# Transformer block: gated convolution mixer, causal attention, two feed-forward layers, norms

A Trainium2 kernel in Tile, and a series of changes to it. Each change is traced through the code, then its result is given.

The kernel runs a mixer, an attention layer and two feed-forward layers over 1024 tokens of width 1024, with RMS norms between them. The float32 operands of the matrix products are split into an F32R high and low part, and `mm3` adds three matmuls into one PSUM bank. Tiles come from shared tags: 14 slots of `h`, 23 of `s` and 8 PSUM banks; q, k, v and the attention outputs, but for the last pair of heads, pass through DRAM tiles. The emission order is set by a software clock: `after(n, fn)` emits `fn` when `tick` has advanced `n` times, and `feed` pulls units of matmul work from a generator in between. Tile derives the waits from that code order, so a read must be emitted after the write it needs.

## The inputs

The reference program's inputs, by name, type and shape:

~~~text
x: float32 [1, 1024, 1024]
even_norm_g: float32 [1, 1024]
even_w_in: float32 [1, 1024, 2048]
even_b_in: float32 [1, 2048]
even_v_ln_g: float32 [1, 512]
even_v_ln_b: float32 [1, 512]
even_w_s: float32 [1, 8, 128, 128]
even_b_s: float32 [1, 8, 128]
even_conv_w: float32 [1, 31, 512]
even_conv_b: float32 [1, 512]
even_conv_ln_g: float32 [1, 512]
even_conv_ln_b: float32 [1, 512]
even_w_out: float32 [1, 1024, 1024]
odd_norm_g: float32 [1, 1024]
odd_w_qkv: float32 [1, 1024, 3072]
odd_w_o: float32 [1, 1024, 1024]
ffn_norm_g: float32 [2, 1024]
ffn_w_up: float32 [2, 1024, 5632]
ffn_conv_w: float32 [2, 3, 5632]
ffn_conv_b: float32 [2, 5632]
ffn_w_down: float32 [2, 2816, 1024]
final_norm_g: float32 [1024]
~~~

## The kernel

This version passes the check below. Parts that the changes do not touch are left out, as marked.

~~~python
from collections import deque
from contextlib import ExitStack
import numpy as np
import concourse.bass as bass
import concourse.tile as tile
from concourse import mybir
from concourse.masks import make_identity
from concourse._compat import with_exitstack
F32 = mybir.dt.float32
F32R = mybir.dt.float32r
AF = mybir.ActivationFunctionType
ALU = mybir.AluOpType
P = 128
D = 1024
S = 1024
NT = S // P
KT = D // P
HALF = 512
DEPTH = 2
AW = 512
NC4 = AW // P
A_HEADS = 8
CONV_W = 31
HD = 64
D_FF = 2816
NPAIR = D_FF // P
EPS = 1e-6
NEG = -1e30
O_GROUPS = ((0, 1), (2, 3, 4), (5, 6, 7))
DMA_TAPS = (6, 10, 9, 7)
PE_TAPS = 12
PE_TAPS_AT = 2
DIAG_AT = 12
DMA_PACE = 3
DMA_STEPS = 8
NORM_POOL = 6
N_EXTRA = 4
N_EXTRA2 = 2
V_LAG = 9
V_LOW = 2
MIX_LAG = 8
W_AT = 6
W_DELAY = 6
U_AHEAD = 16
U_NEXT = 2
V_SLACK = 2.5
QKV_ORDER = (("v", 0), ("v", 1), ("kq", 0), ("kq", 1), ("kq", 2), ("kq", 3),
             ("kq", 4), ("kq", 5), ("kq", 6), ("kq", 7), ("v", 2), ("v", 3))
LEAD = 6
VLAG = 3
SET_AT = 11
LATE_SPLIT = 6
LATE_FIRST = 6
O_RATES = (0.25, 0.25, 0.3, 0.3, 0.3, 0.4, 0.4, 0.4)
H_TILES = 14
S_TILES = 23
NKP = NPAIR // 2
D_TAIL = 6
RAMP_AT = 56
W_SUMS_FROM = 4
W_SUMS_UP = 9
W_SUMS_AT = 20
START_AT = 8
N_PLAIN = 2
class Ticker:
# ... lines 66 to 69 left out
    def after(self, n, fn, late=0):
        self.due.setdefault(self.t + n, []).append((late, len(self.due), fn))
    def tick(self, n=1):
        for _ in range(n):
            self.t += 1
            for _, _, fn in sorted(self.due.pop(self.t, []), key=lambda e: e[0]):
                fn()
            for h in self.hooks:
                h()
    def until(self, cond):
        guard = 0
        while not cond():
            self.tick()
            guard += 1
            assert guard < 10000
# ... lines 85 to 101 left out
    def step(self, us):
        self.backlog = max(0.0, self.backlog - us)
@with_exitstack
def block_kernel(ctx, tc, io, out):
# ... lines 106 to 112 left out
    cpool = ctx.enter_context(tc.tile_pool(name="cpool", bufs=1))
    smpool = ctx.enter_context(tc.tile_pool(name="smpool", bufs=6))
    hpool = ctx.enter_context(tc.tile_pool(name="hpool", bufs=H_TILES))
    spool = ctx.enter_context(tc.tile_pool(name="spool", bufs=S_TILES))
    pspool = ctx.enter_context(
        tc.tile_pool(name="pspool", bufs=8, space=bass.MemoryType.PSUM))
    dpool = ctx.enter_context(
        tc.tile_pool(name="dpool", bufs=1, space=bass.MemoryType.DRAM))
# ... lines 121 to 124 left out
    def stile(shape=(P, D), dt=F32, name="s"):
        return spool.tile(list(shape), dt, tag="s", name=nm(name))
    def bank(name="ps"):
        return pspool.tile([P, HALF], F32, tag="ps", name=nm(name))
    def htile(shape=(P, 2, D), dt=F32R, name="h"):
        return hpool.tile(list(shape), dt, tag="h", name=nm(name))
    def hpair(shape, name):
        t = htile([P, 2, int(np.prod(shape[1:]))], name=name)
        if len(shape) == 2:
            return t[:, 0, :], t[:, 1, :]
        a, b = shape[1:]
        return tuple(t[:, z, :].rearrange("p (a b) -> p a b", a=a, b=b) for z in range(2))
    ident = cpool.tile([P, P], F32, tag="ident", name="ident")
    make_identity(nc, ident)
    mhalf = cpool.tile([P, 4], F32, tag="mhalf", name="mhalf")
    nc.gpsimd.memset(mhalf, -0.5)
    def param(key, shape, l=None):
        t = cpool.tile(list(shape), F32, tag=key, name=nm(key))
        nc.sync.dma_start(t, io[key] if l is None else io[key][l])
        return t
    def f32v(ap):
        return ap.bitcast(F32)
    def hi_of(hi, src):
        nc.scalar.copy(hi, src)
    def lo_of(lo, src, hi, eng=None):
        (eng or vec).tensor_tensor(lo, src, f32v(hi), op=ALU.subtract)
    def split(src, hi, lo, eng=None):
        hi_of(hi, src)
        lo_of(lo, src, hi, eng)
    class Weights:
        def __init__(self, groups):
# ... lines 156 to 162 left out
            self.lo_at = 1
        def fetch(self):
            if self.nf < len(self.items):
                raw = stile(name="wr")
                nc.sync.dma_start(raw, self.items[self.nf])
                self.nf += 1
                self.raws.append(raw)
        def split_next(self, now=False):
            if not self.raws:
                self.fetch()
# ... lines 173 to 176 left out
            hi_of(hi, raw)
            def low():
                lo_of(lo, raw, hi, self.lo_eng)
                self.fetch()
# ... lines 181 to 185 left out
        def take(self, spread, delay=0):
# ... lines 187 to 195 left out
            return ws
    def mm3(out_ap, st, mv, first, last):
        nc.tensor.matmul(out_ap, st[0], mv[0], start=first, stop=False)
        nc.tensor.matmul(out_ap, st[0], mv[1], start=False, stop=False)
        nc.tensor.matmul(out_ap, st[1], mv[0], start=False, stop=last)
    def col(i):
        return slice(i, i + 1)
    def inv_sqrt_seed(sm, v, y0):
        pool.tensor_tensor(sm[:, y0], sm[:, v], mhalf[:, :v.stop - v.start], op=ALU.pow)
# ... lines 205 to 220 left out
    def operand(name):
        return tuple(htile([P, 4, HALF], name=name + z) for z in "hl")
    class Normed:
        def __init__(self, raw=False, keep=None):
            self.blocks = {}
            self.done = [0, 0]
            self.raw = {} if raw else None
            self.keep = keep
        def block(self, t, b):
            if (t, b) not in self.blocks:
                self.blocks[(t, b)] = operand("hT")
            return self.blocks[(t, b)]
        def at(self, t):
            def pick(k, cs=slice(0, HALF)):
                hi, lo = self.block(t, k // 4)
                return hi[:, k % 4, cs], lo[:, k % 4, cs]
            return pick
        def wait(self, t):
            tk.until(lambda: self.done[t] == 4)
            return self.at(t)
# ... lines 241 to 243 left out
    def rms_start(x_t):
        xn = stile(name="xn")
        sm = smpool.tile([P, 8], F32, tag="sm", name=nm("sm"))
# ... lines 247 to 251 left out
        def root():
            inv_sqrt_newton(sm, col(1), col(2), col(3), col(4))
        return xn, sm, mean, root
    def rms_scale(xn, sm, x_t, gb, on_pool):
        if on_pool:
            nc.scalar.activation(xn, x_t, AF.Copy, scale=sm[:, 4:5])
            pool.tensor_tensor(xn, xn, gb, op=ALU.mult)
        else:
            vec.scalar_tensor_tensor(xn, x_t, sm[:, 4:5], gb,
                                           op0=ALU.mult, op1=ALU.mult)
    def norm_tile(i, x_t, gb, hT, on_pool, start=False, more=0):
        st = {}
        extra = N_EXTRA + more if on_pool else N_EXTRA2
        def a():
            st["xn"], st["sm"], st["mean"], st["root"] = rms_start(x_t)
# ... lines 267 to 303 left out
        after(5 + extra, e)
    def first_half(hT, ws, outs):
        for q in range(2):
            x = hT.wait_tile(2 * q + 1)
            cs = slice(q * 256, q * 256 + 256)
            for n, (wh, wl) in enumerate(ws):
                whv = wh.rearrange("p (k c) -> p k c", k=KT)
                wlv = wl.rearrange("p (k c) -> p k c", k=KT)
                if q == 0:
                    outs[(n, 0)] = bank("psu")
                for k in range(KT):
                    mm3(outs[(n, 0)][:, cs], (whv[:, k, :], wlv[:, k, :]),
                        x(k, cs), k == 0, k == KT - 1)
                    if k % 4 == 3:
                        yield
    def up_units(hT, ws, outs, done=None, early=False, halves=(0, 1)):
        if early:
            yield from first_half(hT, ws, outs)
            for n in range(len(ws)):
                after(1, lambda n=n: done(n, 0))
        for t in halves[1:] if early else halves:
            x = hT.wait(t)
            for n, (wh, wl) in enumerate(ws):
                whv = wh.rearrange("p (k c) -> p k c", k=KT)
                wlv = wl.rearrange("p (k c) -> p k c", k=KT)
                ps = bank("psu")
                outs[(n, t)] = ps
                for k in range(KT):
                    mm3(ps, (whv[:, k, :], wlv[:, k, :]), x(k), k == 0, k == KT - 1)
                    if k == KT - 1 and done is not None:
                        after(1, lambda n=n, t=t: done(n, t))
                    if k % 2 == 1:
                        yield
    def drive(gen):
        for _ in gen:
            tick()
    def down_units(acts, ws, xs, then=None, to=None, tiles=range(NT)):
        to = to or xs
        n = len(ws)
        for i in tiles:
            for t in range(2):
                sl = slice(t * HALF, (t + 1) * HALF)
                ps = bank("psd")
                for j in range(n):
                    ah, al = acts[j]
                    mm3(ps, (ah(i), al(i)), (ws[j][0][:, sl], ws[j][1][:, sl]),
                        j == 0, j == n - 1)
                    if j % 2 == 1 and j < n - 1:
                        yield
                after(1, lambda i=i, sl=sl, ps=ps: vec.tensor_tensor(
                    to[i][:, sl], ps, xs[i][:, sl], op=ALU.add))
                yield
            if then is not None:
                after(1, lambda i=i: then(i))
    def down_group(*args, **kw):
        drive(down_units(*args, **kw))
    def tok_view(hi, lo):
        return (lambda i: hi[:, i * P:(i + 1) * P], lambda i: lo[:, i * P:(i + 1) * P])
    def mix(x_src, hT, then, late):
# ... lines 363 to 366 left out
        sides = dpool.tile([NC4, P, S], F32, tag="sides", name="sides")
# ... lines 368 to 399 left out
        def queue_conv(c, h):
# ... lines 401 to 412 left out
            def dma_tap(j):
# ... lines 414 to 420 left out
                else:
                    nc.scalar.activation(t, h, AF.Copy, scale=cw[:, c, j:j + 1])
                def add():
                    if start:
                        nc.gpsimd.dma_start(sides[c], t)
                    else:
                        nc.gpsimd.dma_start(sides[c][:, s:], t[:, :S - s], accum_op=ALU.add)
                    if not dma_todo[c]:
                        after(1, close)
# ... lines 430 to 460 left out
        for c in range(NC4):
            outs, st = {}, {}
            def done(n, t, c=c, outs=outs, st=st):
                if n != 1:
                    return
                sl = slice(t * HALF, (t + 1) * HALF)
                if t == 0:
                    st["sig"], st["h"] = stile(name="sig"), stile(name="h")
                nc.scalar.activation(st["sig"][:, sl], outs[(1, t)], AF.Sigmoid,
                                     bias=b_in[:, 12 + c:13 + c])
                vec.scalar_tensor_tensor(
                    st["h"][:, sl], outs[(0, t)], b_in[:, 8 + c:9 + c], st["sig"][:, sl],
                    op0=ALU.add, op1=ALU.mult)
                if t == 1:
                    queue_conv(c, st["h"])
# ... lines 476 to 484 left out
        def v_chain(i, ps):
            e = i % 2
            if e == 0:
                v_pair["t"] = stile([P, 2, AW], name="vn")
                v_pair["sm"] = smpool.tile([P, 32], F32, tag="sm2", name=nm("sm2"), bufs=3)
# ... lines 490 to 529 left out
        for i in range(NT):
            if i == PE_TAPS_AT:
                pe_taps()
            x = hT.wait(i // 4)
            cs = slice((i % 4) * P, (i % 4 + 1) * P)
            ps = bank("psv")
# ... lines 536 to 595 left out
        for c in range(NC4):
            outs = {}
            def done(n, t, c=c, outs=outs):
                if t == 0:
                    us[c] = stile(name="u")
                sl = slice(t * HALF, (t + 1) * HALF)
                nc.scalar.activation(us[c][:, sl], outs[(0, t)], AF.Gelu_apprx_tanh,
                                     bias=b_in[:, c:c + 1])
                if t == 1:
                    mix_pair(c)
# ... lines 606 to 610 left out
        def yb_chain(t):
            yns = [None] * 4
            sm = smpool.tile([P, 48], F32, tag="sm4", name=nm("sm4"), bufs=1)
# ... lines 614 to 633 left out
            def rows(q):
                if q % 2 == 0:
                    st["yn"] = stile([P, 2, AW], name="yn")
                yns[q] = yn = st["yn"][:, q % 2, :]
                nc.scalar.activation(yn, st["ps"][q], AF.Identity,
                                     bias=sm[:, 32 + q:33 + q], scale=sm[:, 44 + q:45 + q])
# ... lines 640 to 670 left out
        def conv_finished():
            return not left[0] and not conv_todo
# ... lines 673 to 686 left out
        def yb_view(c):
            def pick(part):
                return lambda i: ybs[(i // 4, c // 2)][part][
                    :, c % 2, (i % 4) * P:(i % 4 + 1) * P]
            return pick(0), pick(1)
# ... lines 692 to 700 left out
    class DownOperands:
        A = {"a11": 0, "a12": 1, "a22": 2, "s2": 3, "s3": 4, "s4": 5, "s1": 6}
        B = {"t1": 0, "t3": 1, "t4": 2, "t2": 3}
        def __init__(self, l):
            self.a = dpool.tile([NKP, 7, P, HALF], F32, tag=f"act{l}", name=f"act{l}")
            self.t = dpool.tile([NKP, 4, P, HALF], F32, tag=f"wt{l}", name=f"wt{l}")
            self.w = io["w_down"][l]
            self.rows, self.raw = {}, {}
        def put(self, j, y):
            n = j // 2
            if j % 2 == 0:
                self.rows[n] = y
                nc.sync.dma_start(self.a[n, 0], y[:, 0:HALF])
                return
            a1, a2 = (t.rearrange("p (z c) -> p z c", z=2) for t in (self.rows.pop(n), y))
            self.store(self.a, n, 1, a2)
            def sums():
                pool.tensor_tensor(a2[:, 1, :], a1[:, 1, :], a2[:, 1, :], op=ALU.add)
                pool.tensor_tensor(a1[:, 1, :], a1[:, 0, :], a1[:, 1, :], op=ALU.subtract)
                pool.tensor_tensor(a1[:, 0, :], a2[:, 1, :], a1[:, 0, :], op=ALU.subtract)
                pool.tensor_tensor(a2[:, 0, :], a2[:, 0, :], a1[:, 0, :], op=ALU.subtract)
                after(1, lambda: (self.store(self.a, n, 3, a1), self.store(self.a, n, 5, a2)))
            after(4, sums)
# ... lines 724 to 731 left out
        def w_sums(self, n):
# ... lines 733 to 737 left out
            after(1, lambda: (self.store(self.t, n, 0, b1), self.store(self.t, n, 2, b2)))
        def load(self, a, b, n):
            t = stile([P, 2, HALF], name="ab")
            nc.sync.dma_start(t[:, 0, :], self.a[n, self.A[a]])
            if b in self.B:
                src = self.t[n, self.B[b]]
            else:
                k, h = 2 * n + int(b[1]) - 1, int(b[2]) - 1
                src = self.w[k * P:(k + 1) * P, h * HALF:(h + 1) * HALF]
            nc.sync.dma_start(t[:, 1, :], src)
            return t
    def up_phase(n_pairs, src, consumer, each=lambda j: None):
        raws = {}
        first = [[] for _ in range(N_PLAIN)]
        def fetch(j):
            if j < n_pairs:
                raws[j] = (stile(name="wr"), stile(name="wr"))
                for n, w in enumerate(src(j)):
                    nc.sync.dma_start(raws[j][n], w)
        def view(part):
            return part.rearrange("p (k c) -> p k c", k=4)
        def first_part(j):
# ... lines 760 to 774 left out
        def split_s(src, shape=(P, 2, HALF)):
# ... lines 776 to 778 left out
            return hi, lo
        def plan(j, lead, early=0):
            if j >= n_pairs:
                return
# ... lines 783 to 809 left out
            after(lead + 9, s4_parts)
        def product(ps, a, b, first, last):
            (ah, al), (bh, bl) = a, b
            ah, al = view(ah), view(al)
# ... lines 814 to 838 left out
        class Pair:
            def __init__(self, j, hT):
                self.hT, self.o, self.cv, self.sn = hT, prep[j], consumer(j), {}
            def part(self, key, e):
                return self.o[key][0][:, e, :], self.o[key][1][:, e, :]
            def snap(self, key):
# ... lines 845 to 881 left out
        def run(hT):
            tk.until(lambda: 1 in raws)
            for n in range(2):
                after(2 + 2 * n, lambda: first_part(1))
            after(10, lambda: fetch(2))
            gens, seen = [], [0]
            def as_they_come():
                while seen[0] < hT.done[1]:
                    after(3, lambda i=seen[0]: t_sums(hT, i))
                    seen[0] += 1
            tk.hooks.append(as_they_come)
            for j in range(N_PLAIN):
                gens.append(plain(j, hT))
                for _ in range(8):
                    next(gens[j])
                    tick()
            hT.wait(1)
            as_they_come()
            tk.hooks.remove(as_they_come)
            for n, m in enumerate((2, 1, 3, 4)):
                for i in range(4):
                    after(2 + (4 * n + i) * 3 // 2, lambda i=i, m=m: t_parts(i, m))
            plan(N_PLAIN, 16, 3)
            after(12, lambda: fetch(3))
            for gen in gens:
                drive(gen)
            for j in range(N_PLAIN, n_pairs):
                plan(j + 1, 14)
                after(4, lambda j=j: fetch(j + 2))
                each(j)
                p = Pair(j, hT)
                p.p12()
                while tails:
                    tails.popleft()()
                p.p6()
                p.p57()
                tails.extend((p.p4, p.p3))
            return tails
        return start, run
    def ffn_up(l, acts):
        fcw = param("fcw", [P, 2 * NPAIR, 3], l)
        fcb = param("fcb", [P, 2 * NPAIR], l)
        def base(y, c, m, sl):
            nc.scalar.activation(y[:, sl], c, AF.Identity, bias=fcb[:, m:m + 1],
                                 scale=fcw[:, m, 2:3])
        def taps(y, c, before, m, sl):
            for tap in (1, 0):
                s = 2 - tap
# ... lines 930 to 939 left out
        class Conv:
            def __init__(self, j):
                self.j, self.y, self.c, self.n = j, {}, {}, 0
            def put(self, n, t, c):
                if n not in self.y:
                    self.y[n] = stile(name="y")
                m = self.j + n * NPAIR
                self.c[(n, t)] = c
                base(self.y[n], c, m, halves[t])
                taps(self.y[n], c, self.c.get((n, 0)) if t else None, m, halves[t])
                self.n += 1
                if n == 0 and t == 1:
                    after(3, lambda: nc.scalar.activation(self.y[0], self.y[0], AF.Silu))
                if self.n == 4:
                    after(6, self.gate)
# ... lines 955 to 957 left out
        def src(j):
            return [io["w_up"][l, j + n * NPAIR].rearrange("p k c -> p (k c)")
                    for n in range(2)]
# ... lines 961 to 965 left out
        return up_phase(NPAIR, src, Conv, each)
    def ffn_down(l, acts, x_src, tails, then, late):
        ops, raws = {}, {}
        xs = {}
# ... lines 970 to 975 left out
        todo_f, todo_p = deque(steps), deque(steps)
        def part(q, n):
            raw = raws.pop((q, n)).rearrange("p z c -> p (z c)")
            if (q, n) in steps[-2:]:
                hi, lo = stile(dt=F32R, name="abh"), stile(dt=F32R, name="abl")
            else:
                hi, lo = hpair([P, D], "ab")
            hi_of(hi, raw)
            after(1, lambda: lo_of(lo, raw, hi))
            ops[(q, n)] = (hi, lo)
        def ahead(n_f, n_p, done):
            while todo_f and len(steps) - len(todo_f) < done + n_f:
                q, n = todo_f.popleft()
# ... lines 989 to 998 left out
        side.update({(1, 2 + 3 * i): (last_sums, W_SUMS_UP + i)
                     for i in range(NKP - W_SUMS_UP)})
        def one(q, n, i, ps, first, last):
            hi, lo = ops[(q, n)]
            c = slice(i * P, (i + 1) * P)
            for k, (a, b) in enumerate(((hi, hi), (hi, lo), (lo, hi))):
                nc.tensor.matmul(ps, a[:, c], b[:, HALF:D], start=first and k == 0,
                                 stop=last and k == 2, skip_group_check=True)
        def add(i, ps, blocks):
            for p, h in blocks:
                x = xs[4 * p + i][:, h * HALF:(h + 1) * HALF]
                vec.tensor_tensor(x, ps, x, op=ALU.add)
# ... lines 1011 to 1017 left out
        for q, (_, _, name, new, blocks) in enumerate(prods):
# ... lines 1019 to 1025 left out
            for m, (n, i) in enumerate(order):
# ... lines 1027 to 1042 left out
                if n == NKP - 1:
                    after(1, lambda i=i, ps=ps, to=blocks: add(i, ps, to))
                    if q in early:
                        after(2 + 3 * i, lambda t=early[q] + i: f.early(t, 1))
                    if q == 5:
                        after(3 + 3 * i, lambda i=i: f(i))
                    elif end:
                        after(1, lambda i=i: f(4 + i), 1)
        return xs
    class Attention:
        def __init__(self):
            def dram(name, shape):
                return dpool.tile(list(shape), F32, tag=name, name=name)
            self.k, self.q, self.v = (dram(z + "_dram", [KT, 2, P, S]) for z in "kqv")
            self.l_dram = dram("l_dram", [KT, 16, P])
            self.o_dram = dram("o_dram", [KT, P, S])
            self.sets = {}
            self.late_ready = False
            def src(j):
                kind, n = QKV_ORDER[j]
                ms = (KT + n, n) if kind == "kq" else (2 * KT + 2 * n, 2 * KT + 2 * n + 1)
                return [io["w_qkv"][m].rearrange("p k c -> p (k c)") for m in ms]
            def each(j):
                if j == N_PLAIN:
                    self.cos, self.sin = (stile(name=k) for k in ("cos", "sin"))
                    nc.sync.dma_start(self.cos, io["cos"])
                    nc.sync.dma_start(self.sin, io["sin"])
                if j == len(QKV_ORDER) - 2:
                    self.mask = stile(name="mask")
                    nc.sync.dma_start(self.mask, io["mask"])
                    after(SET_AT, lambda: self.load_set(0))
                    after(2, self.late_weights)
            self.start, self.products = up_phase(len(QKV_ORDER) - 1, src, self.heads, each)
            self.src = src
        def project(self, hT):
            self.hT = hT
            self.tails = self.products(hT)
        def late_weights(self):
            self.late_w = []
            def one(src):
                raw = stile(name="wr")
                nc.sync.dma_start(raw, src)
                def parts():
                    hi, lo = stile(dt=F32R, name="wh"), stile(dt=F32R, name="wl")
                    hi_of(hi, raw)
                    after(1, lambda: lo_of(lo, raw, hi))
                    self.late_w.append((hi, lo))
                after(4, parts)
            for n, w in enumerate(self.src(len(QKV_ORDER) - 1)):
                after(1 + 2 * n, lambda w=w: one(w))
        def late_block(self):
            raw = htile([P, 4, HALF], F32, "hr")
            nc.sync.dma_start(raw, self.hT.keep.rearrange("i p c -> p i c"))
            def parts():
                hi, lo = self.hT.blocks[(1, 0)] = operand("hT")
                v = raw.rearrange("p i (k t) -> p k i t", k=4)
                hv, lv = (z.rearrange("p k (i t) -> p k i t", i=4) for z in (hi, lo))
                def low():
                    for k in range(4):
                        lo_of(lv[:, k], v[:, k], hv[:, k])
                    self.late_ready = True
                for k in range(4):
                    hi_of(hv[:, k], v[:, k])
                after(1, low)
            after(LATE_SPLIT, parts)
        def late_units(self):
            j = len(QKV_ORDER) - 1
            outs, cv = {}, self.heads(j)
            for t in range(2):
                while t and not self.late_ready:
                    yield "wait"
                yield from up_units(self.hT, self.late_w, outs,
                                    lambda n, t: cv.put(n, t, outs[(n, t)]), halves=(t,))
        def heads(self, j):
            kind, m = QKV_ORDER[j]
            raw, seen = {}, [0, 0]
            att = self
            class Take:
                def put(self, n, t, c):
                    if not seen[n]:
                        raw[n] = stile(name="r" + kind)
                    nc.scalar.copy(raw[n][:, t * HALF:(t + 1) * HALF], c)
                    seen[n] += 1
                    if seen[n] == 2:
                        if kind == "kq":
                            att.rotate(raw[n], (att.q if n else att.k)[m])
                        else:
                            att.turn_v(raw[n], 2 * m + n)
            return Take()
        def rotate(self, raw, dst):
# ... lines 1133 to 1140 left out
            def m1():
                vec.tensor_tensor(raw, raw, self.cos, op=ALU.mult)
            def add():
                vec.tensor_tensor(raw, raw, st["sw"], op=ALU.add)
            def hi():
# ... lines 1146 to 1175 left out
            def store():
                for e in range(2):
                    nc.sync.dma_start(self.v[hp, e],
                                      f32v(v2[e].rearrange("p t c -> p (t c)")))
            after(2, lambda: half(0))
            after(4, lambda: half(1))
        def load_set(self, hp):
            if hp >= KT:
                return
            st = {}
            def load(t, z, src):
                nc.sync.dma_start(f32v(t[z * HD:(z + 1) * HD, :, :]),
                                  src.rearrange("(e p) s -> p e s", e=2))
            def first():
                st["q1"], st["k"] = htile([P, 2, S], name="q"), htile([P, 2, S], name="k")
                for z in range(2):
                    load(st["q1"], z, self.q[hp, 0])
                for z in range(2):
                    load(st["k"], z, self.k[hp, z])
            def second():
                q2, v = htile([P, 2, S], name="q"), htile([P, 2, S], name="v")
                for z in range(2):
                    load(q2, z, self.q[hp, 1])
                nc.sync.dma_start(f32v(v), self.v[hp].rearrange("e p s -> p e s"))
                self.sets[hp] = (st["k"], (st["q1"], q2),
                                 v.rearrange("p e (t c) -> p e t c", c=P))
            first()
            after(2, second)
        def run(self, x_dram, then, late):
            sets, mask = self.sets, self.mask
            o_dram, l_dram = self.o_dram, self.l_dram
            lsum = {}
            def scores(hp, e, qi, p):
                n = P * (qi + 1)
                if hp not in lsum:
                    lsum[hp] = smpool.tile([P, 16], F32, tag="lsum", name=nm("lsum"), bufs=2)
                sm = smpool.tile([P, 8], F32, tag="sma", name=nm("sma"))
                k, qs, _ = sets[hp]
                k, qs = k[:, e, :], [q[:, e, qi * P:(qi + 1) * P] for q in qs]
                pss = []
# ... lines 1216 to 1225 left out
                def top():
                    for a, w, ps in pss:
                        vec.tensor_tensor_reduce(
                            out=p[:, a:a + w], in0=ps[:, :w],
                            in1=mask[:, S - n + a:S - n + a + w],
                            op0=ALU.add, op1=ALU.min, scale=-0.125,
                            scalar=-0.125 * NEG if a == 0 else sm[:, 0:1],
                            accum_out=sm[:, 0:1] if a == 0 else sm[:, 1:2])
                def ex():
                    c = e * 8 + qi
                    m = 0 if n <= HALF else 1
                    nc.scalar.activation(p, p, AF.Exp, bias=sm[:, m:m + 1], scale=-1.0,
                                         accum_out=lsum[hp][:, c:c + 1])
                after(1, top, 1)
                after(2, ex, 2)
            JORDER = (3, 2, 0, 1)
            steps = [(hp, e, j, g) for hp in range(KT) for e in range(2) for j in JORDER
                     for g in range(j + 1)]
            first = {}
            for gi, (hp, e, j, g) in enumerate(steps):
                first.setdefault((hp, e, j), gi)
            s_at = {}
            for (hp, e, j), gi in first.items():
                s_at.setdefault(gi - LEAD, []).append((hp, e, j, 0))
                s_at.setdefault(gi - LEAD + 1, []).append((hp, e, j, 1))
            ptiles = {}
            def do_scores(hp, e, j, odd):
                n0, n1 = P * (2 * j + 1), P * (2 * j + 2)
                if not odd:
                    if n0 + n1 <= S:
                        t = stile(name="p")
                        ptiles[(hp, e, j)] = (t[:, :n0], t[:, n0:n0 + n1])
                    else:
                        ptiles[(hp, e, j)] = (stile(name="p")[:, :n0], None)
                elif ptiles[(hp, e, j)][1] is None:
                    ptiles[(hp, e, j)] = (ptiles[(hp, e, j)][0], stile(name="p")[:, :n1])
                scores(hp, e, 2 * j + odd, ptiles[(hp, e, j)][odd])
            diag = deque()
            def diag_tiles():
                for _ in range(VLAG):
                    tt = stile([P, 2, HALF], F32R, name="ttd")
                    pool.memset(f32v(tt[:, :, 0:P]), 0.0)
                    diag.append(tt)
# ... lines 1269 to 1271 left out
            def turn(hp, e, j, g):
# ... lines 1273 to 1278 left out
                else:
                    tt = stile([P, 2, HALF], F32R, name="tt")
                tts[(hp, e, j, g)] = tt
                c = 0
                for n, kb in enumerate(key_order(j, g)):
                    ks = slice(kb * P, (kb + 1) * P)
                    if kb == last:
                        c = P
                    else:
                        nc.tensor.transpose(pt[:, 256 * n:256 * n + P], pa[:, ks], ident)
                    nc.tensor.transpose(pt[:, 256 * n + P:256 * n + 256], pb[:, ks], ident)
                after(1, lambda: hi_of(tt[:, 0, c:], pt[:, c:]))
                after(2, lambda: lo_of(tt[:, 1, c:], pt[:, c:], tt[:, 0, c:]))
            def key_order(j, g):
                return (2 * g + 1, 2 * g) if g == j else (2 * g, 2 * g + 1)
            def value(hp, e, j, g):
                v2 = sets[hp][2][:, e]
                half = j // 2
                new = j in (3, 0) and g == 0
                if new:
                    pos[0] = bank("po")
                po = pos[0]
                c = slice((j % 2) * 256, (j % 2) * 256 + 256)
                tt = tts.pop((hp, e, j, g))
                last = 2 * j + 1
                for n, kb in enumerate(key_order(j, g)):
                    for z in range(2):
                        nc.tensor.matmul(po[:, c], v2[:, kb, :],
                                         tt[:, z, 256 * n:256 * n + 256],
                                         start=(g == 0 and n == 0 and z == 0),
                                         stop=(g == j and n == 1 and z == 1))
                if j in (2, 1) and g == j:
                    if hp not in outs_o:
                        outs_o[hp] = [stile(name="o") for _ in range(2)]
                    def ev():
                        for z in range(2):
                            o = outs_o[hp][z][e * HD:(e + 1) * HD,
                                              half * HALF:(half + 1) * HALF]
                            nc.scalar.copy(o, po[z * HD:(z + 1) * HD, :])
                        if e == 1 and j == 1:
                            finish_pair(hp)
                    after(1, ev)
            def finish_pair(hp):
# ... lines 1322 to 1331 left out
                def c():
                    st["row"] = smpool.tile([16, P], F32, tag="lrow", name=nm("lrow"), bufs=1)
# ... lines 1334 to 1336 left out
                    st["r"] = r = stile(name="r")
                    for e in range(2):
                        src = l_dram[hp, 8 * e:8 * e + 8, :].rearrange("a b -> (a b)")
                        nc.sync.dma_start(r[e * HD:(e + 1) * HD, :], src.partition_broadcast(HD))
                def f():
                    eng.tensor_tensor(o, o, st["r"], op=ALU.mult)
                    if hp < KT - 1:
                        nc.sync.dma_start(o_dram[hp], o)
                        if hp == O_GROUPS[0][-1]:
                            after(4, lambda: group(0))
                    else:
                        o_split(hp, o)
                after(1, a)
                after(4, b)
                after(5, c)
                after(6, d)
                after(13, f)
            o_acts, w_o = {}, {}
            def o_split(hp, o):
                oh, ol = hpair([P, S], "o")
                split(o, oh, ol, pool if hp < KT - 1 else None)
                after(3 if hp < KT - 1 else 1,
                      lambda: o_acts.update({hp: tok_view(oh, ol)}))
            def fetch(hp, w):
                t = stile(name="wr" if w else "ot")
                nc.sync.dma_start(t, io["w_o"][hp * P:(hp + 1) * P, :] if w else o_dram[hp])
                def parts():
                    if not w:
                        o_split(hp, t)
                        return
                    hi, lo = hpair([P, D], "w")
                    hi_of(hi, t)
                    after(1, lambda: lo_of(lo, t, hi))
                    w_o[hp] = (hi, lo)
                after(6, parts)
            def group(n, pace=3):
                todo = [(k, w) for k in O_GROUPS[n] for w in (True, False)
                        if w or k < KT - 1]
                for m, (k, w) in enumerate(todo):
                    after(1 + pace * m, lambda k=k, w=w: fetch(k, w))
            def ready(ks):
                return all(k in o_acts and k in w_o for k in ks)
            def x_load(xs, i):
                xs[i] = stile(name="x")
                nc.sync.dma_start(xs[i], x_dram[i * P:(i + 1) * P, :])
            def units():
                yield from self.late_units()
                for n, ks in enumerate(O_GROUPS[:-1]):
                    while not ready(ks):
                        yield "wait"
                    xs = {}
                    for i in range(2):
                        x_load(xs, i)
                    def store(i, xs=xs):
                        nc.sync.dma_start(x_dram[i * P:(i + 1) * P, :], xs.pop(i))
                    for i in range(NT):
                        if i + 2 < NT:
                            x_load(xs, i + 2)
                        yield from down_units([o_acts[k] for k in ks], [w_o[k] for k in ks],
                                              xs, store, tiles=[i])
                    after(1, lambda n=n: group(n + 1, 3 if n else 2))
            fill = units()
            state = {"done": 0, "want": 0.0, "end": False}
            def feed(n):
                state["want"] += n
                while state["done"] < state["want"] and not state["end"]:
                    got = next(fill, "end")
                    if got == "end":
                        state["end"] = True
                    elif got == "wait":
                        state["want"] = state["done"]
                        break
                    state["done"] += 1
            diag_tiles()
            while self.tails:
                self.tails.popleft()()
            self.late_block()
            for _ in range(LATE_FIRST):
                feed(1)
                tick()
            for gi in range(-LEAD, 0):
                for a in s_at.get(gi, ()):
                    do_scores(*a)
                feed(1)
                tick(2)
            for gi, step in enumerate(steps):
                hp = step[0]
                if gi % 20 == 0:
                    after(2 * VLAG + 2, lambda hp=hp: self.load_set(hp + 1))
                for a in s_at.get(gi, ()):
                    do_scores(*a)
                feed(O_RATES[hp] / 2)
                tick()
                turn(*step)
                feed(O_RATES[hp] / 2)
                if gi >= VLAG:
                    value(*steps[gi - VLAG])
                tick()
            for step in steps[-VLAG:]:
                feed(1)
                tick(2)
                value(*step)
            while not state["end"]:
                feed(1)
                tick()
            xn = {}
            for i in range(3):
                x_load(xn, i)
            ks = O_GROUPS[-1]
            tk.until(lambda: ready(ks))
            late()
            f = then(xn)
            for i in range(NT):
                if i + 3 < NT:
                    x_load(xn, i + 3)
                down_group([o_acts[k] for k in ks], [w_o[k] for k in ks], xn, f, tiles=[i])
            return xn
    def rows(w, ks):
        return [w[k * P:(k + 1) * P, :] for k in ks]
    def mix_groups():
        w_in = [io["w_in"][m].rearrange("p k c -> p (k c)") for m in range(16)]
        g = [[w_in[8 + c], w_in[12 + c]] for c in range(NC4)]
        g += [[io["w_v"][k] for k in range(4)]]
        g += [[w_in[c]] for c in range(NC4)]
        return g + [rows(io["w_out"], ks) for ks in ((0, 1), (2, 3), (4, 5, 6, 7))]
    gain_row = {"mix": 0, "attn": 1, "ffn0": 2, "ffn1": 3}
    x_drams = {ph: dpool.tile([S, D], F32, tag=f"x_{ph}", name=f"x_{ph}")
               for ph in ("ffn0", "attn", "ffn1")}
    def norm_into(ph):
        gb = load_gain(gain_row[ph])
        hT = Normed(True, dpool.tile([4, P, HALF], F32, tag="keep", name="keep")
                    if ph == "attn" else None)
        def then(xs):
            def f(i):
                norm_tile(i, xs[i], gb, hT, i < NORM_POOL, more=2 * (ph == "ffn1"))
                nc.sync.dma_start(x_drams[ph][i * P:(i + 1) * P, :], xs[i])
            return f
        return hT, then
    def final(xs):
        gb = load_gain(4)
        st = {}
        def square(i, h):
            if i not in st:
                st[i] = stile(name="xn"), smpool.tile([P, 8], F32, tag="smf",
# ... lines 1481 to 1488 left out
        def f(i):
            xn, sm = st[i]
            x_t = xs[i]
            def mean():
                vec.scalar_tensor_tensor(sm[:, 1:2], sm[:, 0:1], 1.0 / D, sm[:, 6:7],
                                         op0=ALU.mult, op1=ALU.add)
                inv_sqrt_seed(sm, col(1), col(2))
            def fin():
                inv_sqrt_newton(sm, col(1), col(2), col(3), col(4))
                for t in range(2):
                    sl = slice(t * HALF, (t + 1) * HALF)
                    vec.scalar_tensor_tensor(xn[:, sl], x_t[:, sl], sm[:, 4:5], gb[:, sl],
                                             op0=ALU.mult, op1=ALU.mult)
                    nc.sync.dma_start(out[i * P:(i + 1) * P, sl], xn[:, sl])
            square(i, 0)
            after(1, mean, 1)
            after(2, fin, 1)
# ... lines 1506 to 1533 left out
        def __init__(self, ph):
            self.ph = ph
        def then(self, xs):
            self.hT, mk = norm_into(self.ph)
            return mk(xs)
# ... lines 1539 to 1579 left out
    def chan(v):
        return v.reshape(-1, P).T
# ... lines 1582 to 1606 left out
def kernel(**inputs):
# ... lines 1608 to 1613 left out
    for name, a in named.items():
        a = np.ascontiguousarray(a)
        arrays[f"in_{name}_dram"] = a
        io[name] = nc.dram_tensor(f"in_{name}_dram", a.shape, mybir.dt.from_np(a.dtype),
                                  kind="ExternalInput").ap()
    out = nc.dram_tensor("out_0_dram", (S, D), F32, kind="ExternalOutput").ap()
# ... lines 1620 to 1624 left out
~~~

## The check

Each version is built for the chip and then run in the instruction-level simulator with its race detector on. The run must end, and the outputs must be finite and agree with the reference within bounds. A version can fail by a data race (a PSUM bank conflict among them), a semaphore race, a deadlock, NaN or inf, wrong values, a read of memory that it has not written, or a refusal by the build. The simulator fills memory that was never written with NaN and refuses most reads of bytes that still belong to an earlier tile. Tile gives a tile its slot at its first write; tiles of one tag take their slots in the order in which the code first writes them, while other ready work may be reordered; a deadlock over slots is found when the kernel is built.

## Change 1, to the kernel above

~~~diff
--- before.py
+++ after.py
@@ -316,12 +316,12 @@
                         x(k, cs), k == 0, k == KT - 1)
                     if k % 4 == 3:
                         yield
-    def up_units(hT, ws, outs, done=None, early=False, halves=(0, 1)):
+    def up_units(hT, ws, outs, done=None, early=False):
         if early:
             yield from first_half(hT, ws, outs)
             for n in range(len(ws)):
                 after(1, lambda n=n: done(n, 0))
-        for t in halves[1:] if early else halves:
+        for t in range(1 if early else 0, 2):
             x = hT.wait(t)
             for n, (wh, wl) in enumerate(ws):
                 whv = wh.rearrange("p (k c) -> p k c", k=KT)
@@ -1097,22 +1097,15 @@
                 hi, lo = self.hT.blocks[(1, 0)] = operand("hT")
                 v = raw.rearrange("p i (k t) -> p k i t", k=4)
                 hv, lv = (z.rearrange("p k (i t) -> p k i t", i=4) for z in (hi, lo))
-                def low():
-                    for k in range(4):
-                        lo_of(lv[:, k], v[:, k], hv[:, k])
-                    self.late_ready = True
                 for k in range(4):
-                    hi_of(hv[:, k], v[:, k])
-                after(1, low)
+                    after(2 * k + 1, lambda k=k: hi_of(hv[:, k], v[:, k]))
+                    after(2 * k + 2, lambda k=k: lo_of(lv[:, k], v[:, k], hv[:, k]))
             after(LATE_SPLIT, parts)
         def late_units(self):
             j = len(QKV_ORDER) - 1
             outs, cv = {}, self.heads(j)
-            for t in range(2):
-                while t and not self.late_ready:
-                    yield "wait"
-                yield from up_units(self.hT, self.late_w, outs,
-                                    lambda n, t: cv.put(n, t, outs[(n, t)]), halves=(t,))
+            yield from up_units(self.hT, self.late_w, outs,
+                                lambda n, t: cv.put(n, t, outs[(n, t)]))
         def heads(self, j):
             kind, m = QKV_ORDER[j]
             raw, seen = {}, [0, 0]
~~~

`late_units` now makes one `up_units` call without the `late_ready` wait, and `late_block` spreads its `hi_of` and `lo_of` calls over eight ticks. Two things are to be checked: whether `hT.blocks[(1, 0)]` is replaced before the second half looks it up, and whether each `hv[:, k]` and `lv[:, k]` is written in code order before the matmuls that read that `k`.

Call T the tick at which `run` calls `self.late_block()`. `after(LATE_SPLIT, parts)` runs `parts` at T+6, and its first line stores the new operand under `(1, 0)`; `pick` calls `self.block(t, k // 4)` at each use. `up_units` yields at every odd `k`, so the first half of the two late weights is eight units. Six are fed at T to T+5, and the lead-in loop, with `feed(1)` and `tick(2)`, feeds the seventh at T+6 and the eighth at T+8. Unit 9, the first of the second half, comes at T+10, four ticks after the replacement, so the lookup finds the new operand.

The writes now fall at T+7+2k for `hi_of` and T+8+2k for `lo_of`. Unit 9 reads k = 0 and 1, written by T+10. Unit 10, at T+12, reads k = 2 and 3. `hv[:, 3]` is written at T+13 and `lv[:, 3]` at T+14.

The matmuls for k = 3 therefore precede both writes in code order, and nothing makes them wait. The slot was taken at the write of k = 0, so those bytes still belong to an earlier `h` tile, and the simulator refuses the read. A chip would multiply stale data.

Verdict: it reads memory that it has not written, or goes out of bounds.

Result: the version read memory that it had not written, or went out of bounds.

~~~text
RuntimeError: Attempt to read data for sbuf tensor hTh_1363_9664 (id: 1051) accessed memory that's potentially conflicting with
  - t3h_1106_8125 (line 130, id: 839)
~~~

## Change 2, to the kernel above

~~~diff
--- before.py
+++ after.py
@@ -46,12 +46,16 @@
 V_SLACK = 2.5
 QKV_ORDER = (("v", 0), ("v", 1), ("kq", 0), ("kq", 1), ("kq", 2), ("kq", 3),
              ("kq", 4), ("kq", 5), ("kq", 6), ("kq", 7), ("v", 2), ("v", 3))
-LEAD = 6
-VLAG = 3
+LEAD = 7
+VLAG = 4
 SET_AT = 11
+O_PACE = 5
+O_LAST_AT = 18
+O_OPEN = 6
+S_STEPS = ((3, 0, 0), (3, 1, 1), (2, 0, 4), (2, 1, 5), (0, 0, 7), (0, 1, 8), (1, 0, 8), (1, 1, 9))
 LATE_SPLIT = 6
 LATE_FIRST = 6
-O_RATES = (0.25, 0.25, 0.3, 0.3, 0.3, 0.4, 0.4, 0.4)
+O_RATES = (0.25, 0.25, 0.35, 0.35, 0.35, 0.4, 0.4, 0.4)
 H_TILES = 14
 S_TILES = 23
 NKP = NPAIR // 2
@@ -1237,17 +1241,15 @@
                     nc.scalar.activation(p, p, AF.Exp, bias=sm[:, m:m + 1], scale=-1.0,
                                          accum_out=lsum[hp][:, c:c + 1])
                 after(1, top, 1)
-                after(2, ex, 2)
+                after(5, ex, 2)
             JORDER = (3, 2, 0, 1)
             steps = [(hp, e, j, g) for hp in range(KT) for e in range(2) for j in JORDER
                      for g in range(j + 1)]
-            first = {}
-            for gi, (hp, e, j, g) in enumerate(steps):
-                first.setdefault((hp, e, j), gi)
             s_at = {}
-            for (hp, e, j), gi in first.items():
-                s_at.setdefault(gi - LEAD, []).append((hp, e, j, 0))
-                s_at.setdefault(gi - LEAD + 1, []).append((hp, e, j, 1))
+            for head in range(2 * KT):
+                for j, odd, at in S_STEPS:
+                    s_at.setdefault(10 * head + at - LEAD, []).append(
+                        (head // 2, head % 2, j, odd))
             ptiles = {}
             def do_scores(hp, e, j, odd):
                 n0, n1 = P * (2 * j + 1), P * (2 * j + 2)
@@ -1288,7 +1290,7 @@
                         nc.tensor.transpose(pt[:, 256 * n:256 * n + P], pa[:, ks], ident)
                     nc.tensor.transpose(pt[:, 256 * n + P:256 * n + 256], pb[:, ks], ident)
                 after(1, lambda: hi_of(tt[:, 0, c:], pt[:, c:]))
-                after(2, lambda: lo_of(tt[:, 1, c:], pt[:, c:], tt[:, 0, c:]))
+                after(3, lambda: lo_of(tt[:, 1, c:], pt[:, c:], tt[:, 0, c:]))
             def key_order(j, g):
                 return (2 * g + 1, 2 * g) if g == j else (2 * g, 2 * g + 1)
             def value(hp, e, j, g):
@@ -1343,7 +1345,7 @@
                     if hp < KT - 1:
                         nc.sync.dma_start(o_dram[hp], o)
                         if hp == O_GROUPS[0][-1]:
-                            after(4, lambda: group(0))
+                            after(4, lambda: group(O_GROUPS[0]))
                     else:
                         o_split(hp, o)
                 after(1, a)
@@ -1367,13 +1369,11 @@
                     hi, lo = hpair([P, D], "w")
                     hi_of(hi, t)
                     after(1, lambda: lo_of(lo, t, hi))
-                    w_o[hp] = (hi, lo)
-                after(6, parts)
-            def group(n, pace=3):
-                todo = [(k, w) for k in O_GROUPS[n] for w in (True, False)
-                        if w or k < KT - 1]
-                for m, (k, w) in enumerate(todo):
-                    after(1 + pace * m, lambda k=k, w=w: fetch(k, w))
+                    after(2, lambda: w_o.update({hp: (hi, lo)}))
+                after(12, parts)
+            def group(ks):
+                for m, (k, w) in enumerate((k, w) for k in ks for w in (True, False)):
+                    after(1 + O_PACE * m, lambda k=k, w=w: fetch(k, w))
             def ready(ks):
                 return all(k in o_acts and k in w_o for k in ks)
             def x_load(xs, i):
@@ -1394,7 +1394,10 @@
                             x_load(xs, i + 2)
                         yield from down_units([o_acts[k] for k in ks], [w_o[k] for k in ks],
                                               xs, store, tiles=[i])
-                    after(1, lambda n=n: group(n + 1, 3 if n else 2))
+                    if n < len(O_GROUPS) - 2:
+                        after(1, lambda n=n: group(O_GROUPS[n + 1]))
+                    else:
+                        after(1, lambda: fetch(KT - 1, True))
             fill = units()
             state = {"done": 0, "want": 0.0, "end": False}
             def feed(n):
@@ -1421,6 +1424,8 @@
                 tick(2)
             for gi, step in enumerate(steps):
                 hp = step[0]
+                if gi == len(steps) - O_LAST_AT:
+                    group(O_GROUPS[-1][:-1])
                 if gi % 20 == 0:
                     after(2 * VLAG + 2, lambda hp=hp: self.load_set(hp + 1))
                 for a in s_at.get(gi, ()):
@@ -1443,13 +1448,36 @@
             for i in range(3):
                 x_load(xn, i)
             ks = O_GROUPS[-1]
+            n = len(ks) - 1
+            tk.until(lambda: ready(ks[:n]))
+            banks = [(i, t) for i in range(NT) for t in range(2)]
+            ps = {}
+            def part(b, js):
+                i, t = b
+                sl = slice(t * HALF, (t + 1) * HALF)
+                if b not in ps:
+                    ps[b] = bank("psd")
+                for j in js:
+                    (ah, al), w = o_acts[ks[j]], w_o[ks[j]]
+                    mm3(ps[b], (ah(i), al(i)), [z[:, sl] for z in w], j == 0, j == n)
+                    if j % 2 == 1 or j == n:
+                        tick()
+            for b in banks[:O_OPEN]:
+                part(b, range(n))
             tk.until(lambda: ready(ks))
             late()
             f = then(xn)
-            for i in range(NT):
-                if i + 3 < NT:
+            for m, b in enumerate(banks):
+                i, t = b
+                if t == 0 and i + 3 < NT:
                     x_load(xn, i + 3)
-                down_group([o_acts[k] for k in ks], [w_o[k] for k in ks], xn, f, tiles=[i])
+                part(b, (n,) if m < O_OPEN else range(n + 1))
+                def add(b=b):
+                    x = xn[b[0]][:, b[1] * HALF:(b[1] + 1) * HALF]
+                    vec.tensor_tensor(x, ps[b], x, op=ALU.add)
+                after(1, add)
+                if t:
+                    after(1, lambda i=i: f(i))
             return xn
     def rows(w, ks):
         return [w[k * P:(k + 1) * P, :] for k in ks]
~~~

The change retimes attention's scores and output projection, fetches the last group's early operands sooner, and opens `O_OPEN` accumulations before its last operand is ready. Two things are to be checked: whether every `fetch` of an `o_dram` row follows, in code order, the store of that row by `finish_pair`, and whether the open `psd` banks leave `pspool` enough slots for later writers.

`steps` has 8 × 20 = 160 entries, so `gi == len(steps) - O_LAST_AT` is step 142. Count ticks from its start, two per step. `group` walks rows 5 and 6, weight before row, at `1 + O_PACE * m`: ticks 1, 6, 11 and 16. Thus `o_dram[5]` is loaded at tick 6 and `o_dram[6]` at tick 16.

Row 5 ends at step 119 and is stored in step 130, in time. Row 6 ends at step 139. With `VLAG = 4`, `value` handles that step in step 143, after tick 3; `after(1, ev)` fires at tick 4 and calls `finish_pair(6)`. Its `after(13, f)` puts `nc.sync.dma_start(o_dram[hp], o)` at tick 17. The load is one tick ahead of the store in code order, so Tile makes the store follow the load, and the load reads 128 × 1024 unwritten elements.

The open `psd` banks number six of eight in `pspool`, and are opened only after the step loop. Two stay free for other writers until `part` finishes the six, in the order they were opened, and each `add` then frees one, so no circle shows in the printed lines. Row 6 arrives as NaN; a chip would project whatever that DRAM held.

Verdict: it produces NaN or inf.

Result: the version produced NaN or inf.

~~~text
NonfiniteError: o_dram_7542 has 131072 nan elements, 100%
~~~

## Change 3, to the kernel above

~~~diff
--- before.py
+++ after.py
@@ -48,9 +48,8 @@
              ("kq", 4), ("kq", 5), ("kq", 6), ("kq", 7), ("v", 2), ("v", 3))
 LEAD = 6
 VLAG = 3
-SET_AT = 11
+SET_AT = 6
 LATE_SPLIT = 6
-LATE_FIRST = 6
 O_RATES = (0.25, 0.25, 0.3, 0.3, 0.3, 0.4, 0.4, 0.4)
 H_TILES = 14
 S_TILES = 23
@@ -316,12 +315,12 @@
                         x(k, cs), k == 0, k == KT - 1)
                     if k % 4 == 3:
                         yield
-    def up_units(hT, ws, outs, done=None, early=False, halves=(0, 1)):
+    def up_units(hT, ws, outs, done=None, early=False):
         if early:
             yield from first_half(hT, ws, outs)
             for n in range(len(ws)):
                 after(1, lambda n=n: done(n, 0))
-        for t in halves[1:] if early else halves:
+        for t in range(1 if early else 0, 2):
             x = hT.wait(t)
             for n, (wh, wl) in enumerate(ws):
                 whv = wh.rearrange("p (k c) -> p k c", k=KT)
@@ -1057,7 +1056,6 @@
             self.l_dram = dram("l_dram", [KT, 16, P])
             self.o_dram = dram("o_dram", [KT, P, S])
             self.sets = {}
-            self.late_ready = False
             def src(j):
                 kind, n = QKV_ORDER[j]
                 ms = (KT + n, n) if kind == "kq" else (2 * KT + 2 * n, 2 * KT + 2 * n + 1)
@@ -1071,7 +1069,7 @@
                     self.mask = stile(name="mask")
                     nc.sync.dma_start(self.mask, io["mask"])
                     after(SET_AT, lambda: self.load_set(0))
-                    after(2, self.late_weights)
+                    after(SET_AT + 4, self.late_weights)
             self.start, self.products = up_phase(len(QKV_ORDER) - 1, src, self.heads, each)
             self.src = src
         def project(self, hT):
@@ -1097,22 +1095,15 @@
                 hi, lo = self.hT.blocks[(1, 0)] = operand("hT")
                 v = raw.rearrange("p i (k t) -> p k i t", k=4)
                 hv, lv = (z.rearrange("p k (i t) -> p k i t", i=4) for z in (hi, lo))
-                def low():
-                    for k in range(4):
-                        lo_of(lv[:, k], v[:, k], hv[:, k])
-                    self.late_ready = True
                 for k in range(4):
-                    hi_of(hv[:, k], v[:, k])
-                after(1, low)
+                    after(2 * k + 1, lambda k=k: hi_of(hv[:, k], v[:, k]))
+                    after(2 * k + 2, lambda k=k: lo_of(lv[:, k], v[:, k], hv[:, k]))
             after(LATE_SPLIT, parts)
         def late_units(self):
             j = len(QKV_ORDER) - 1
             outs, cv = {}, self.heads(j)
-            for t in range(2):
-                while t and not self.late_ready:
-                    yield "wait"
-                yield from up_units(self.hT, self.late_w, outs,
-                                    lambda n, t: cv.put(n, t, outs[(n, t)]), halves=(t,))
+            yield from up_units(self.hT, self.late_w, outs,
+                                lambda n, t: cv.put(n, t, outs[(n, t)]))
         def heads(self, j):
             kind, m = QKV_ORDER[j]
             raw, seen = {}, [0, 0]
@@ -1182,25 +1173,18 @@
         def load_set(self, hp):
             if hp >= KT:
                 return
-            st = {}
+            k, q1, q2, v = (htile([P, 2, S], name=z) for z in ("k", "q", "q", "v"))
             def load(t, z, src):
                 nc.sync.dma_start(f32v(t[z * HD:(z + 1) * HD, :, :]),
                                   src.rearrange("(e p) s -> p e s", e=2))
-            def first():
-                st["q1"], st["k"] = htile([P, 2, S], name="q"), htile([P, 2, S], name="k")
-                for z in range(2):
-                    load(st["q1"], z, self.q[hp, 0])
-                for z in range(2):
-                    load(st["k"], z, self.k[hp, z])
-            def second():
-                q2, v = htile([P, 2, S], name="q"), htile([P, 2, S], name="v")
-                for z in range(2):
-                    load(q2, z, self.q[hp, 1])
-                nc.sync.dma_start(f32v(v), self.v[hp].rearrange("e p s -> p e s"))
-                self.sets[hp] = (st["k"], (st["q1"], q2),
-                                 v.rearrange("p e (t c) -> p e t c", c=P))
-            first()
-            after(2, second)
+            for z in range(2):
+                load(q1, z, self.q[hp, 0])
+            for z in range(2):
+                load(k, z, self.k[hp, z])
+            for z in range(2):
+                load(q2, z, self.q[hp, 1])
+            nc.sync.dma_start(f32v(v), self.v[hp].rearrange("e p s -> p e s"))
+            self.sets[hp] = k, (q1, q2), v.rearrange("p e (t c) -> p e t c", c=P)
         def run(self, x_dram, then, late):
             sets, mask = self.sets, self.mask
             o_dram, l_dram = self.o_dram, self.l_dram
@@ -1407,22 +1391,22 @@
                         state["want"] = state["done"]
                         break
                     state["done"] += 1
+            tails = self.tails
             diag_tiles()
-            while self.tails:
-                self.tails.popleft()()
-            self.late_block()
-            for _ in range(LATE_FIRST):
-                feed(1)
-                tick()
             for gi in range(-LEAD, 0):
                 for a in s_at.get(gi, ()):
                     do_scores(*a)
-                feed(1)
-                tick(2)
+                if tails:
+                    tails.popleft()()
+                    if not tails:
+                        self.late_block()
+                else:
+                    feed(2)
+                    tick(2)
             for gi, step in enumerate(steps):
                 hp = step[0]
                 if gi % 20 == 0:
-                    after(2 * VLAG + 2, lambda hp=hp: self.load_set(hp + 1))
+                    after(2 * VLAG + 2 if hp else 2, lambda hp=hp: self.load_set(hp + 1))
                 for a in s_at.get(gi, ()):
                     do_scores(*a)
                 feed(O_RATES[hp] / 2)
~~~

The change interleaves `tails` with the lead-in scores, loads each set at once and earlier, delays `late_weights`, and spreads the split in `late_block` without `late_ready`. Two things are to be checked: whether the `h` tiles of `load_set` and `late_block` get slots without a circular wait, and whether `hv[:, k]` and `lv[:, k]` are written before second-half matmuls read them.

`tails` holds two entries, `p.p4` and `p.p3`, so `late_block` runs in lead-in step -5; call that tick T. The last tail precedes it, so the products' operands other than the `hT` blocks have no later reader. Blocks (0,0), (0,1) and (1,1) take six `h` slots, set 0 four, `raw` one and the new operand two: 13 of 14. Set 1 is loaded at T+10, after unit 8 has read the four first-half tiles for the last time, which again makes 13. No circle shows from T on; what the products still hold when set 0 is loaded is in lines left out.

Steps -4 to -1 each do `feed(2)` and `tick(2)`, so the eight first-half units of the two late weights are out by T+6, and step 0 starts at T+8. There `feed(O_RATES[hp] / 2)` lifts `want` to 8.125 and emits unit 9, which reads k = 0 and 1. `parts` ran at T+6: `hv[:, 0]` is written at T+7, `lv[:, 0]` at T+8, but `hv[:, 1]` at T+9.

The k = 1 matmul thus reads bytes of an earlier `h` tile, and the simulator refuses it. The later `late_weights` cannot rescue this: a list still empty at T would drop the late v products altogether.

Verdict: it reads memory that it has not written, or goes out of bounds.

Result: the version read memory that it had not written, or went out of bounds.

~~~text
RuntimeError: Attempt to read data for sbuf tensor hTh_1376_9697 (id: 1058) accessed memory that's potentially conflicting with
  - t3h_1106_8125 (line 129, id: 839)
~~~
